# A change to a kernel

A Trainium2 kernel in Tile. Each change is traced through the code before it is run; then its result is given, and at the end why.

## The inputs

From the reference program:

~~~python
D_MODEL = 1024
BATCH = 1
SEQ = 256
DEPTH = 2
D_MIX = D_MODEL
SB_WIDTH = D_MIX // 2
CONV_WIDTH = D_MIX - SB_WIDTH
SB_HEAD_DIM = 64
SB_HEADS = SB_WIDTH // SB_HEAD_DIM
CONV_K = 3
Q_BLOCK = 128
D_FF = 7 * D_MODEL // 2
N_EXPERTS = 8
TOP_K = 2
D_PLE = 256
N_DENSE = (DEPTH + 1) // 2
N_MOE = DEPTH // 2
D_IN_PROJ = 3 * SB_WIDTH + 3 * CONV_WIDTH
EPS = 1e-6
kernel_name = "hybrid_stickbreak_shortconv_moe_ple"
_drawn_inputs = setup_inputs
def setup_inputs(seed: int = 0) -> dict:
    key = jax.random.key(seed)
    ks = jax.random.split(key, 24)
    def nrm(k, shape, scale):
        return jax.random.normal(k, shape, jnp.float32) * scale
    def gain(k, shape):
        return 1.0 + 0.02 * jax.random.normal(k, shape, jnp.float32)
    return {
        "x": nrm(ks[0], (BATCH, SEQ, D_MODEL), 1.0),
        "p": nrm(ks[1], (DEPTH, BATCH, SEQ, D_PLE), 1.0),
        "mix_norm_g": gain(ks[2], (DEPTH, D_MODEL)),
        "w_in": nrm(ks[3], (DEPTH, D_MODEL, D_IN_PROJ), D_MODEL ** -0.5),
        "q_norm_g": gain(ks[4], (DEPTH, SB_HEAD_DIM)),
        "k_norm_g": gain(ks[5], (DEPTH, SB_HEAD_DIM)),
        "conv_w": nrm(ks[6], (DEPTH, CONV_K, CONV_WIDTH), CONV_K ** -0.5),
        "conv_b": nrm(ks[7], (DEPTH, CONV_WIDTH), 0.02),
        "attn_out_g": gain(ks[8], (DEPTH, SB_WIDTH)),
        "conv_out_g": gain(ks[9], (DEPTH, CONV_WIDTH)),
        "w_o": nrm(ks[10], (DEPTH, D_MIX, D_MODEL), D_MIX ** -0.5),
        "ffn_norm_g": gain(ks[11], (DEPTH, D_MODEL)),
        "dense_w1": nrm(ks[12], (N_DENSE, D_MODEL, D_FF), D_MODEL ** -0.5),
        "dense_w3": nrm(ks[13], (N_DENSE, D_MODEL, D_FF), D_MODEL ** -0.5),
        "dense_w2": nrm(ks[14], (N_DENSE, D_FF, D_MODEL), D_FF ** -0.5),
        "router_w": nrm(ks[15], (N_MOE, D_MODEL, N_EXPERTS), D_MODEL ** -0.5),
        "moe_w1": nrm(ks[16], (N_MOE, N_EXPERTS, D_MODEL, D_FF), D_MODEL ** -0.5),
        "moe_w3": nrm(ks[17], (N_MOE, N_EXPERTS, D_MODEL, D_FF), D_MODEL ** -0.5),
        "moe_w2": nrm(ks[18], (N_MOE, N_EXPERTS, D_FF, D_MODEL), D_FF ** -0.5),
        "ple_norm_g": gain(ks[19], (DEPTH, D_MODEL)),
        "ple_gate_w": nrm(ks[20], (DEPTH, D_MODEL, D_MODEL), D_MODEL ** -0.5),
        "ple_proj_w": nrm(ks[21], (DEPTH, D_PLE, D_MODEL), D_PLE ** -0.5),
    }
def setup_inputs(seed=0):
    import zlib
    import numpy as np
    out = dict(_drawn_inputs(seed))
    spreads = {}
    factors = {'q_norm_g': 3.925,
     'k_norm_g': 7.594,
     'attn_out_g': 2.98,
     'conv_out_g': 2.71,
     'ple_norm_g': 29.512,
     'ffn_norm_g': 3.111}
    for name, (base, spread) in spreads.items():
        noise = np.random.default_rng([zlib.crc32(name.encode()), seed]).standard_normal(out[name].shape)
        drawn = base * np.exp(spread * noise) if base else spread * noise
        out[name] = __import__('jax').numpy.asarray(drawn.astype(out[name].dtype))
    for name, factor in factors.items():
        out[name] = (out[name] * factor).astype(out[name].dtype)
    return out
~~~

## The kernel

This version passes the check below. Parts that the changes do not touch are left out, as marked.

~~~python
from contextlib import ExitStack
import concourse.bass as bass
import concourse.tile as tile
from concourse import mybir
from concourse._compat import with_exitstack
F32 = mybir.dt.float32
BF16 = mybir.dt.bfloat16
F32R = mybir.dt.float32r
I32 = mybir.dt.int32
AF = mybir.ActivationFunctionType
ALU = mybir.AluOpType
AX = mybir.AxisListType
PSUM = bass.MemoryType.PSUM
P = 128
D = 1024
S = 256
NT = S // P
KD = D // P
NE = 8
# ... lines 20 to 25 stand in the diff
C_W, C_B = 64, 88
G_Q, G_K = 96, 98
ROUTER = 100
NPAR = 164
C_ID, C_LT, C_GT, C_ONE, C_IOTA, C_E = 0, 128, 256, 384, 512, 640
NCONST = 704
@with_exitstack
def trunk(ctx: ExitStack, tc: tile.TileContext, a, out):
    nc = tc.nc
    pool = lambda name, bufs=1, **k: ctx.enter_context(tc.tile_pool(name=name, bufs=bufs, **k))
    const = pool("const")
    state = pool("state")
    rawp = pool("rawp", 9)
    wp = pool("wp", 3)
    xp = pool("xp", 2)
    small = pool("small", 2)
    junkp = pool("junkp", 1)
    acc = pool("acc", 4, space=PSUM)
    mm = pool("mm", 2, space=PSUM)
    tp = pool("tp", 2, space=PSUM)
    par = const.tile([P, NPAR], F32, name="par")
    nc.scalar.dma_start(par, a["par"])
    cst = const.tile([P, NCONST], F32, name="cst")
    ident = cst[:, C_ID:C_ID + P]
    lt = cst[:, C_LT:C_LT + P]
    gt = cst[:, C_GT:C_GT + P]
    ones = cst[:, C_ONE:C_ONE + P]
    iota = cst[:, C_IOTA:C_IOTA + P]
    elow = cst[:, C_E:C_E + 64].rearrange("p (e f) -> p e f", f=NE)
    mhalf = const.tile([P, 8], F32, name="mhalf")
    nc.vector.memset(mhalf, -0.5)
    gqk = const.tile([P, 2], F32, name="gqk")
    nc.vector.scalar_tensor_tensor(gqk, par[:, G_Q:G_Q + 2], 0.125, par[:, G_K:G_K + 2],
                                   op0=ALU.mult, op1=ALU.mult)
    h = [state.tile([P, D], F32, name=f"h{t}") for t in range(NT)]
    def load(src, w=2048):
# ... lines 62 to 70 stand in the diff
        for i in range(pieces):
            cs = slice(i * n, (i + 1) * n)
# ... lines 73 to 81 stand in the diff
        nc.tensor.matmul(ps, lh, rh, start=False, stop=stop)
    def rstd(dst, ss, n):
        ms = small.tile(list(ss.shape), F32, tag="ms", name="ms")
        nc.vector.tensor_scalar(ms, ss, 1.0 / n, EPS, op0=ALU.mult, op1=ALU.add)
        nc.gpsimd.tensor_tensor(dst, ms, mhalf[:, 0:ss.shape[-1]], op=ALU.pow)
    class TokenRstd:
        def __init__(self):
            self.ss = small.tile([P, 2, NT], F32, tag="ss", name="ss")
            self.r = None
        def part(self, n):
            for t in range(NT):
                junk = junkp.tile([P, 512], BF16, tag="junk", name="junk")
                nc.scalar.activation(junk, h[t][:, n * 512:(n + 1) * 512], AF.Square,
                                     accum_out=self.ss[:, n, t:t + 1])
        def done(self):
            nc.vector.tensor_add(self.ss[:, 0, :], self.ss[:, 0, :], self.ss[:, 1, :])
            self.r = small.tile([P, NT], F32, tag="r", name="r")
            rstd(self.r, self.ss[:, 0, :], D)
    def scaled_split(dh, dl, src, g):
        nc.scalar.activation(dh, src, AF.Identity, scale=g)
        nc.vector.scalar_tensor_tensor(dl, src, g, dh.bitcast(F32), op0=ALU.mult, op1=ALU.subtract)
    def x_tiles():
        return (xp.tile([P, KD, S], F32R, tag="xh", name="xh"),
                xp.tile([P, KD, S], F32R, tag="xl", name="xl"))
    class Transposed:
        def __init__(self, g0):
            self.g0 = g0
            self.h, self.l = x_tiles()
            self.rs = TokenRstd()
        def step(self, k, pl=tp, tag="t"):
            pt = pl.tile([P, 512], F32, tag=tag, name="pt")
            for t in range(NT):
                for kk in range(2):
                    nc.tensor.transpose(pt[:, kk * S + t * P:kk * S + (t + 1) * P],
                                        h[t][:, (k + kk) * P:(k + kk + 1) * P], ident)
            for kk in range(2):
                scaled_split(self.h[:, k + kk, :], self.l[:, k + kk, :], pt[:, kk * S:(kk + 1) * S],
                             par[:, self.g0 + k + kk:self.g0 + k + kk + 1])
        def rest(self):
            self.step(4)
            self.step(6)
            self.rs.part(0)
            self.rs.part(1)
            self.rs.done()
    def run(chunks, between=()):
        between = dict(between)
        for i, c in enumerate(chunks):
# ... lines 129 to 140 stand in the diff
            ts = slice(t * P, (t + 1) * P)
# ... lines 142 to 151 stand in the diff
    def banks(name, pl=acc, tag="acc"):
# ... lines 153 to 173 stand in the diff
            qT, kT = qk[:, 0], qk[:, 1]
            v = a1.tile([P, NT, 512], F32, tag="v", name="v")
            qn = {}
            def tokens_in():
                for t in range(NT):
                    nc.sync.dma_start(h[t], a["x"][t])
                rs.part(0)
                rs.part(1)
                rs.done()
                nc.sync.dma_start(cst, a["cst"])
            def qkv_done(j):
                def done(t, ps):
                    rt = rs.r[:, t:t + 1]
                    if j == 2:
                        nc.scalar.activation(v[:, t, :], ps, AF.Identity, scale=rt)
                        return
                    sq = a1.tile([P, 512], F32, tag="sq", name="sq")
                    nc.scalar.activation(sq, ps, AF.Square, scale=rt)
                    s8 = small.tile([P, NH], F32, tag="s8", name="s8")
                    nc.vector.reduce_sum(s8, sq.rearrange("p (a d) -> p a d", d=DH), axis=AX.X)
                    r8 = small.tile([P, NH], F32, tag="r8", name="r8")
                    rstd(r8, s8, DH)
                    nc.vector.tensor_scalar(r8, r8, rt, None, op0=ALU.mult)
                    n = ap.tile([P, 512], F32, tag="qn", name="qn")
                    nc.vector.tensor_mul(n.rearrange("p (a d) -> p a d", d=DH),
                                         ps.rearrange("p (a d) -> p a d", d=DH),
                                         r8.rearrange("p (a o) -> p a o", o=1).broadcast_to([P, NH, DH]))
                    qn[j, t] = n
                return done
# ... lines 203 to 216 left out
            def spread():
# ... lines 218 to 222 left out
                nc.scalar.copy(rbc, prb[:, 0:S])
                nc.scalar.activation(r2bc, prb[:, 0:S], AF.Square)
            mh, ml = x_tiles()
            sqs = [a1.tile([P, S], F32, tag=f"sqs{i}", name="sqs") for i in range(2)]
            def mixed(i, k, src):
                gcol = (G_ATT, G_CONV)[i] + l * 4 + k
                scaled_split(mh[:, i * 4 + k, :], ml[:, i * 4 + k, :], src, par[:, gcol:gcol + 1])
                if k == 0:
                    nc.scalar.activation(sqs[i], src, AF.Square)
                else:
                    sq = ap.tile([P, S], F32, tag="sqk", name="sqk")
                    nc.scalar.activation(sq, src, AF.Square)
# ... lines 235 to 237 left out
            def scores(i):
                hp, hs = i // 2, slice(i % 2 * DH, (i % 2 + 1) * DH)
# ... lines 240 to 259 left out
                nc.vector.tensor_sub(lb, lb, later[:, 0:384])
                w = ap.tile([P, 3, P], F32, tag="tt", name="w", bufs=4)
                nc.scalar.activation(w.rearrange("p c q -> p (c q)"), lb, AF.Exp)
                nc.gpsimd.tensor_mul(w[:, 0:3:2, :], w[:, 0:3:2, :], mask)
                hd[i] = w
            def values(i):
                hp, hs = i // 2, slice(i % 2 * DH, (i % 2 + 1) * DH)
                w = hd.pop(i)
                if i % 2 == 0:
                    hd["po"] = tp.tile([P, 512], F32, tag="t", name="po")
                po = hd["po"]
                hc = slice(i * DH, (i + 1) * DH)
                nc.tensor.matmul(po[hs, 0:S], v[:, 0, hc], w.rearrange("p c q -> p (c q)")[:, 0:S],
                                 start=True, stop=False)
                nc.tensor.matmul(po[hs, P:S], v[:, 1, hc], w[:, 2, :], start=False, stop=True)
                if i % 2 == 1:
                    mixed(0, hp, po[:, 0:S])
            g = a1.tile([P, 4, S + 2], F32, tag="g", name="g")
            nc.vector.memset(g[:, :, 0:2], 0.0)
# ... lines 279 to 285 stand in the diff
                for k in range(KD):
                    mm3(ps[:, 0:S], wh[:, k, ms], wl[:, k, ms], xh[:, k, :], xl[:, k, :],
                        start=(k == 0), stop=(k == KD - 1))
                if j == 0:
                    nc.vector.tensor_mul(g[:, c, 2:], ps[:, 0:S], r2bc)
                elif j == 1:
                    nc.vector.tensor_mul(g[:, c, 2:], ps[:, 0:S], g[:, c, 2:])
                else:
                    bs = a1.tile([P, S], F32, tag="bs", name="bs")
                    nc.vector.tensor_mul(bs, ps[:, 0:S], rbc)
                    cv = ap.tile([P, S], F32, tag="cv", name="cv")
                    tap = lambda i: par[:, C_W + l * 12 + i * 4 + c:C_W + l * 12 + i * 4 + c + 1]
                    nc.vector.tensor_scalar(cv, g[:, c, 2:], tap(2), par[:, C_B + l * 4 + c:C_B + l * 4 + c + 1],
                                            op0=ALU.mult, op1=ALU.add)
                    for i in (1, 0):
                        nc.vector.scalar_tensor_tensor(cv, g[:, c, i:i + S], tap(i), cv,
                                                       op0=ALU.mult, op1=ALU.add)
                    nc.vector.tensor_mul(cv, cv, bs)
                    mixed(1, c, cv)
            chunks = []
# ... lines 306 to 313 stand in the diff
                    chunks.append(lambda j=j, c=c: conv_chunk(j, c))
            if l:
                put(0, xt.rest)
            else:
                put(1, tokens_in)
            put(5, head_T(0, 0))
            put(6, head_T(0, 1))
            put(8, spread)
            put(9, head_T(1, 0))
            put(10, head_T(1, 1))
            for i in range(NH):
                put(11 + i + 4, lambda i=i: values(i))
                put(11 + i + 2, lambda i=i: weigh(i))
                put(11 + i, lambda i=i: scores(i))
            put(8, lambda: tc.keep_in_program_order(nc.scalar.preload_act_table_set("natural_log_exp_and_others")))
            run(chunks, between)
            rm = [None, None]
            wait = []
            def part_rstd(i):
                pss_ = tp.tile([P, 512], F32, tag="t", name="pss")
                for t in range(NT):
                    nc.tensor.matmul(pss_[:, t:t + 1], sqs[i][:, t * P:(t + 1) * P], ones[:, 0:1],
                                     start=True, stop=True)
                rm[i] = small.tile([P, NT], F32, tag=f"rm{i}", name="rm")
                rstd(rm[i], pss_[:, 0:NT], 512)
                while wait:
                    wait.pop(0)()
            def out_done(i, n):
                def done(t, ps):
                    def add():
                        hn = h[t][:, n * 512:(n + 1) * 512]
                        nc.vector.scalar_tensor_tensor(hn, ps, rm[i][:, t:t + 1], hn, op0=ALU.mult, op1=ALU.add)
                    if rm[i] is None:
                        wait.append(add)
# ... lines 348 to 354 stand in the diff
            c2(); c3()
            part_rstd(1)
            c4(); c5()
            nxt = after()
            c6()
            nxt.step(0)
            c7()
            nxt.step(2)
            return nxt
    def hidden_T(m, fp):
        pt = tp.tile([P, 512], F32, tag="t", name="pt")
        for c in range(4):
            nc.tensor.transpose(pt[:, c * P:(c + 1) * P], m[:, c * P:(c + 1) * P], ident)
        th = fp.tile([P, 4, P], F32R, tag="th", name="th")
        tl = fp.tile([P, 4, P], F32R, tag="tl", name="tl")
        pv = pt.rearrange("p (c q) -> p c q", q=P)
        nc.scalar.copy(th, pv)
        nc.vector.tensor_sub(tl, pv, th.bitcast(F32))
        return th, tl
    def dense(l, xt):
        with tc.tile_pool(name="ffn", bufs=4) as fp:
# ... lines 376 to 382 stand in the diff
                        if accs[t][n] is None:
                            accs[t][n] = acc.tile([P, 512], F32, tag="acc", name="y")
                        th, tl = hts[t]
                        for c in range(2):
                            mm3(accs[t][n], th[:, hf * 2 + c, :], tl[:, hf * 2 + c, :],
                                wh[:, c, ns], wl[:, c, ns],
                                start=(b == 0 and hf == 0 and c == 0),
                                stop=(b == NB - 1 and hf == 1 and c == 1))
            prev = None
            for b in range(NB):
                ss = {}
                ms = {}
                def gate_done(t, ps):
                    ss[t] = fp.tile([P, 512], F32, tag="s", name="s")
                    nc.scalar.activation(ss[t], ps, AF.Silu, scale=xt.rs.r[:, t:t + 1])
                def up_done(t, ps):
# ... lines 399 to 406 stand in the diff
                    nxt = [hidden_T(ms[0], fp)]
                    down(b - 1, 1, prev)
                    nxt.append(hidden_T(ms[1], fp))
                    prev = nxt
                else:
                    prev = [hidden_T(ms[t], fp) for t in range(NT)]
            down(NB - 1, 0, prev)
            down(NB - 1, 1, prev)
            for n in range(2):
                for t in range(NT):
                    hn = h[t][:, n * 512:(n + 1) * 512]
                    nc.vector.tensor_add(hn, hn, accs[t][n])
    class Route:
        def __init__(self, l):
            self.l = l
            self.rs = TokenRstd()
            self.hh = rawp.tile([P, NT, D], F32R, tag="raw", name="hh")
            self.hl = rawp.tile([P, NT, D], F32R, tag="raw", name="hl")
            self.hT = xp.tile([P, KD, S], F32, tag="xh", name="hT")
            self.lg = [mm.tile([P, 512], F32, tag="mm", name="plg") for _ in range(NT)]
            self.rg = const.tile([P, KD, NE], F32, tag="rg", name="rg")
            nc.vector.tensor_mul(self.rg, par[:, ROUTER:ROUTER + 64].rearrange("p (k e) -> p k e", e=NE),
                                 par[:, G_FFN + l * 8:G_FFN + l * 8 + 8]
                                 .rearrange("p (k o) -> p k o", o=1).broadcast_to([P, KD, NE]))
# ... lines 431 to 433 left out
        def half(self, n, t):
# ... lines 435 to 437 left out
            ts = slice(t * P, (t + 1) * P)
            nc.scalar.copy(self.hT[:, n * 4:n * 4 + 2, ts], pt[:, 0:2, :])
# ... lines 440 to 442 left out
        def logits(self, n, t):
            for k in range(n * 4, n * 4 + 4):
                nc.tensor.matmul(self.lg[t][:, 0:NE], self.hT[:, k, t * P:(t + 1) * P], self.rg[:, k, :],
                                 start=(k == 0), stop=(k == KD - 1))
        def parts(self, n):
            cs = slice(n * 512, (n + 1) * 512)
            for t in range(NT):
                nc.scalar.copy(self.hh[:, t, cs], h[t][:, cs])
                nc.vector.tensor_sub(self.hl[:, t, cs], h[t][:, cs], self.hh[:, t, cs].bitcast(F32))
        def choose(self, fill, mp, rp):
            self.mp, self.rp = mp, rp
            sh4 = [P, NT, NE, NE]
            lg = rp.tile([P, NT, NE], F32, tag="lg", name="lg")
            for t in range(NT):
                nc.vector.tensor_copy(lg[:, t, :], self.lg[t][:, 0:NE])
# ... lines 458 to 467 left out
            rank = rp.tile([P, NT, NE], F32, tag="rank", name="rank")
            nc.vector.reduce_sum(rank, big, axis=AX.X)
            sel = mp.tile([P, NT, NE], F32, tag="sel", name="sel")
            selb = rp.tile([P, NT, NE], BF16, tag="selb", name="selb")
            nc.vector.tensor_single_scalar(selb, rank, 1.5, op=ALU.is_lt)
            nc.vector.tensor_single_scalar(sel, rank, 1.5, op=ALU.is_lt)
            pp = tp.tile([P, 512], F32, tag="t", name="ppos")
            ltb, oneb = self.bits[:, 0, :], self.bits[:, 1, :]
            fill[0]()
            nc.tensor.matmul(pp[:, 0:8], ltb, selb[:, 0, :], start=True, stop=True)
            nc.tensor.matmul(pp[:, 8:16], ltb, selb[:, 1, :], start=True, stop=False)
            nc.tensor.matmul(pp[:, 8:16], oneb, selb[:, 0, :], start=False, stop=True)
            nc.tensor.matmul(pp[:, 16:24], oneb, selb[:, 0, :], start=True, stop=False)
            nc.tensor.matmul(pp[:, 16:24], oneb, selb[:, 1, :], start=False, stop=True)
            pos = mp.tile([P, NT, NE], F32, tag="pos", name="pos")
            nc.vector.tensor_copy(pos.rearrange("p t e -> p (t e)"), pp[:, 0:16])
            self.sel, self.pos, self.lgs, self.cnts = sel, pos, lg, pp
            fill[1]()
        def gates(self):
            mp, rp, r, lg = self.mp, self.rp, self.rs.r, self.lgs
            bc = lambda c: c.rearrange("p (t o) -> p t o", o=1).broadcast_to([P, NT, NE])
            self.r = mp.tile([P, NT], F32, tag="rk", name="rk")
# ... lines 490 to 493 left out
            gate = mp.tile([P, NT, NE], F32, tag="gate", name="gate")
# ... lines 495 to 503 left out
            self.cnt = mp.tile([P, 1], I32, tag="cnt", name="cnt")
            nc.vector.tensor_copy(self.cnt, cmax)
            self.gate = gate
    class Gather:
        def __init__(self, rt, pos, es, mp):
            self.rt, self.n, self.mp = rt, len(es), mp
            self.sl = mp.tile([P, NT, self.n, P], F32R, tag="sl", name="sl")
            for t in range(NT):
                for i, e in enumerate(es):
# ... lines 513 to 515 left out
        def step(self, k):
            w = self.n * P
            pt = tp.tile([P, 512], F32, tag="t", name="pg")
            for kk in range(2):
                i = 0
                for t in range(NT):
                    for src in (self.rt.hl, self.rt.hh):
                        nc.tensor.matmul(pt[:, kk * S:kk * S + w], src[:, t, (k + kk) * P:(k + kk + 1) * P],
                                         self.sl[:, t, :, :].rearrange("p i s -> p (i s)"),
                                         start=(i == 0), stop=(i == 2 * NT - 1))
                        i += 1
            for kk in range(2):
                gc = G_FFN + self.rt.l * 8 + k + kk
                scaled_split(self.h[:, k + kk, 0:w], self.l[:, k + kk, 0:w], pt[:, kk * S:kk * S + w],
                             par[:, gc:gc + 1])
        def slots(self, i):
            pt = tp.tile([P, 512], F32, tag="t", name="psl")
            sl = [self.sl[:, t, i, :].bitcast(F32) for t in range(NT)]
            for t in range(NT):
                nc.tensor.transpose(pt[:, t * P:(t + 1) * P], sl[t], ident)
            for t in range(NT):
                nc.tensor.matmul(pt[:, S:S + 1], sl[t], self.rt.r[:, t:t + 1], start=(t == 0), stop=(t == NT - 1))
            slT = self.mp.tile([P, S], F32R, tag="slT", name="slT")
            rk = self.mp.tile([P, 1], F32, tag="rslot", name="rslot")
            nc.vector.tensor_copy(rk, pt[:, S:S + 1])
            nc.vector.tensor_copy(slT, pt[:, 0:S])
            return slT, rk
    def expert_up(ws, b, g, i, rk, fp):
        ts = slice(i * P, (i + 1) * P)
        st = {}
# ... lines 546 to 552 stand in the diff
                    start=(kk == 0), stop=(kk == KD - 1))
            if hf == 1:
                if j == 0:
                    st["s"] = fp.tile([P, 512], F32, tag="s", name="s")
                    nc.scalar.activation(st["s"], st[0], AF.Silu, scale=rk())
                else:
                    st["m"] = fp.tile([P, 512], F32, tag="m", name="m")
                    nc.vector.scalar_tensor_tensor(st["m"], st[1], rk(), st["s"], op0=ALU.mult, op1=ALU.mult)
        return [lambda j=j, hf=hf: chunk(j, hf) for j in range(2) for hf in range(2)], st
    def expert_down(w2, b, ht, ys):
        def chunk(hf):
# ... lines 564 to 570 stand in the diff
                    mm3(ys[n], th[:, hf * 2 + c, :], tl[:, hf * 2 + c, :], wh[:, c, ns], wl[:, c, ns],
                        start=(b == 0 and hf == 0 and c == 0), stop=(b == NB - 1 and hf == 1 and c == 1))
        return [lambda: chunk(0), lambda: chunk(1)]
    def y_split(ys, y, n):
        if not y:
            t = rawp.tile([P, 2, D], F32R, tag="raw", name="y")
            y.extend((t[:, 0], t[:, 1]))
        ns = slice(n * 512, (n + 1) * 512)
        nc.scalar.copy(y[0][:, ns], ys[n])
        nc.vector.tensor_sub(y[1][:, ns], ys[n], y[0][:, ns].bitcast(F32))
    def combine(y, slT, gcol, n):
        ns = slice(n * 512, (n + 1) * 512)
        for t in range(NT):
            pc = tp.tile([P, 512], F32, tag="t", name="pc")
            nc.tensor.matmul(pc, slT[:, t * P:(t + 1) * P], y[1][:, ns], start=True, stop=False)
            nc.tensor.matmul(pc, slT[:, t * P:(t + 1) * P], y[0][:, ns], start=False, stop=True)
            nc.vector.scalar_tensor_tensor(h[t][:, ns], pc, gcol(t), h[t][:, ns], op0=ALU.mult, op1=ALU.add)
    class Moe:
        def __init__(self, rt, m1, mp):
            self.rt, self.m1, self.mp = rt, m1, mp
        def main(self, fill):
            mp, rt = self.mp, self.rt
            col = lambda e: slice(e, e + 1)
# ... lines 594 to 597 left out
            rt.logits(1, 0)
            rt.logits(1, 1)
            rt.parts(1)
            rt.choose(fill[0:2], self.m1, self.m1)
            make = lambda p: Gather(rt, rt.pos, [col(2 * p), col(2 * p + 1)], mp)
            g = {0: make(0)}
            fill[2]()
            g[0].step(0)
            g[0].step(2)
            fill[3]()
            g[0].step(4)
            g[0].step(6)
            rt.rs.part(0)
            rt.rs.part(1)
            rt.rs.done()
            rt.gates()
            ys = {e: [] for e in range(NE)}
            yp = {e: [] for e in range(NE)}
            ht = None
            sT = {}
# ... lines 618 to 627 stand in the diff
                    up[1]()
                    if b == 1 and e:
                        combine(yp[e - 1], sT[e - 1][0], gcol, 0)
                    up[2]()
                    if b == 1 and e:
                        combine(yp[e - 1], sT[e - 1][0], gcol, 1)
                    up[3]()
                    if e % 2 == 1 and e < NE - 1:
                        if b == 2:
                            g[e // 2 + 1] = make(e // 2 + 1)
                        if 3 <= b < 7:
                            g[e // 2 + 1].step((b - 3) * 2)
                    if dn:
                        dn[0]()
                    ht = hidden_T(st["m"], mp)
                    if dn:
                        dn[1]()
                        if pb == NB - 1:
# ... lines 646 to 653 stand in the diff
                combine(yp[e], sT[e][0], lambda t: rt.gate[:, t, col(e)], n)
        def over(self):
            rt, mp = self.rt, self.mp
            pos2 = self.m1.tile([P, NT, NE], F32, tag="pos2", name="pos2")
            nc.vector.tensor_single_scalar(pos2, rt.pos, float(-P), op=ALU.add)
            with tc.For_i(0, NE, 1) as e:
                ce = bass.ds(e, 1)
                g = Gather(rt, pos2, [ce], mp)
                for k in range(0, KD, 2):
                    g.step(k)
                slT, rk = g.slots(0)
                ys, y = [], []
                w = lambda name: (lambda b, hf: a[name][ce, b, hf].rearrange("o p n -> (o p) n"))
                for b in range(NB):
                    up, st = expert_up([w("m_w1"), w("m_w3")], b, g, 0, lambda: rk, mp)
                    run(up)
                    run(expert_down(w("m_w2"), b, hidden_T(st["m"], mp), ys))
                for n in range(2):
                    y_split(ys, y, n)
                    combine(y, slT, lambda t: rt.gate[:, t, ce], n)
    def embedding(l, pp_):
        pp = pp_.tile([P, NT, D], F32, tag="pp", name="pp")
# ... lines 676 to 684 stand in the diff
            ns = slice(n * 512, (n + 1) * 512)
            ps = acc.tile([P, 512], F32, tag="acc", name="ppp")
            for k in range(2):
# ... lines 688 to 694 stand in the diff
                    cs = slice(n * 512 + c * S, n * 512 + (c + 1) * S)
                    sg = p2.tile([P, S], F32, tag="sg", name="sg")
                    nc.scalar.activation(sg, ps[:, c * S:(c + 1) * S], AF.Sigmoid, scale=xt.rs.r[:, t:t + 1])
                    nc.vector.tensor_mul(sg, sg, pp[:, t, cs])
                    if l == 0:
                        nc.vector.tensor_add(h[t][:, cs], h[t][:, cs], sg)
                    else:
                        nc.vector.tensor_add(sg, sg, h[t][:, cs])
                        nc.sync.dma_start(out[t][:, cs], sg)
# ... lines 704 to 710 stand in the diff
            def make():
                res["x"] = nxt()
                res["x"].step(0)
            between[6] = [make]
# ... lines 715 to 721 stand in the diff
            prep, pp = embedding(0, pp_)
            prep[0]()
            prep[1]()
            xt = Transposed(G_PLE)
            xt.step(0)
            prep[2]()
            xt.step(2)
            prep[3]()
            mix = gated_embedding(0, pp, xt, p2, lambda: Transposed(G_MIX + 8))
        rt = mixer(1, mix, lambda: Route(1))
        rt.parts(0)
        with tc.tile_pool(name="moe1", bufs=1) as m1, tc.tile_pool(name="moe2", bufs=2) as mp, \
# ... lines 734 to 752 stand in the diff
    c = np.ascontiguousarray
    def rows(w, kb, nb):
        lead = w.shape[:-2]
        k, n = w.shape[-2:]
        w = w.reshape(*lead, k // (kb * P), kb, P, n // nb, nb)
        i = len(lead)
        w = w.transpose(*range(i), i + 3, i, i + 2, i + 1, i + 4)
        return c(w.reshape(*lead, n // nb, k // (kb * P), P, kb * nb))
    def down(w):
        lead = w.shape[:-2]
        w = w.reshape(*lead, NB, 2, 2, P, D)
        i = len(lead)
        return c(w.transpose(*range(i), i, i + 1, i + 3, i + 2, i + 4).reshape(*lead, NB, 2, P, 2 * D))
    w_in = np.empty((2, 6, 2, P, 2048), np.float32)
    w_in[:, 0:3] = rows(f["w_in"][:, :, 0:1536], 4, 512)
    w_in[:, 3:6] = rows(f["w_in"][:, :, 1536:], 8, 256).reshape(2, 3, 2, P, 2048)
    par = np.empty((P, NPAR), np.float32)
    col = lambda g, n: g.reshape(2, n, P).transpose(2, 0, 1).reshape(P, 2 * n)
    par[:, G_MIX:G_MIX + 16] = col(f["mix_norm_g"], 8)
# ... lines 772 to 779 left out
    par[:, ROUTER:ROUTER + 64] = f["router_w"][0].reshape(8, P, NE).transpose(1, 0, 2).reshape(P, 64)
# ... lines 781 to 787 left out
    e = np.arange(NE)
    cst[:, C_E:C_E + 64] = (e[None, :] < e[:, None]).reshape(1, 64)
    return {
        "x": c(f["x"].reshape(NT, P, D)),
        "xT": c(f["x"].reshape(S, KD, P).transpose(2, 1, 0)),
        "pT": c(f["p"].reshape(2, S, 2, P).transpose(0, 3, 2, 1)),
        "par": par,
        "cst": cst,
        "w_in": w_in,
        "w_o": rows(f["w_o"], 4, 512),
        "w_g": rows(f["ple_gate_w"], 4, 512),
        "w_p": c(f["ple_proj_w"].reshape(2, 2, P, D).transpose(0, 2, 1, 3).reshape(2, P, 2 * D)),
        "d_w1": rows(f["dense_w1"][0], 4, 512),
        "d_w3": rows(f["dense_w3"][0], 4, 512),
        "d_w2": down(f["dense_w2"][0]),
        "m_w1": rows(f["moe_w1"][0], 4, 512),
        "m_w3": rows(f["moe_w3"][0], 4, 512),
        "m_w2": down(f["moe_w2"][0]),
    }
def kernel(**inputs):
# ... lines 808 to 812 left out
    aps = {n: nc.dram_tensor(n, v.shape, mybir.dt.from_np(v.dtype), kind="ExternalInput").ap()
           for n, v in arrays.items()}
    out = nc.dram_tensor("out", (NT, P, D), F32, kind="ExternalOutput").ap()
# ... lines 816 to 818 left out
    return r.results[0]["out"].reshape(1, S, D)
~~~

## The check

Each version is built for the chip and then run in the instruction-level simulator with its race detector on. The run must end, and the outputs must be finite and agree with the reference within bounds. A version can fail by a data race, a semaphore race, a deadlock, NaN or inf, wrong values, a read of memory that it has not written, or a refusal by the build. The simulator fills memory that was never written with NaN and refuses most reads of bytes that still belong to an earlier tile. Tile gives a tile its slot at its first write; tiles of one tag take their slots in the order in which the code first writes them, while other ready work may be reordered; a deadlock over slots is found when the kernel is built.

## Change 1, to the kernel above

~~~diff
--- before.py
+++ after.py
@@ -20,6 +20,7 @@
 NH = 8
 DH = 64
 NB = 7
+AHEAD = 3
 EPS = 1e-6
 G_MIX, G_FFN, G_PLE = 0, 16, 32
 G_ATT, G_CONV = 48, 56
@@ -62,9 +63,7 @@
         raw = rawp.tile([P, w], F32, tag="raw", name="raw")
         nc.sync.dma_start(raw, src)
         return raw
-    grain = [4]
-    def split(raw, w=2048, pieces=None):
-        pieces = grain[0] if pieces is None else pieces
+    def split(raw, w=2048, pieces=1):
         wh = wp.tile([P, w], F32R, tag="wh", name="wh")
         wl = wp.tile([P, w], F32R, tag="wl", name="wl")
         n = w // pieces
@@ -73,9 +72,48 @@
             nc.scalar.copy(wh[:, cs], raw[:, cs])
             nc.vector.tensor_sub(wl[:, cs], raw[:, cs], wh[:, cs].bitcast(F32))
         return wh, wl
-    def weights(src, n, raw=None):
-        wh, wl = split(load(src) if raw is None else raw)
-        return wh.rearrange("p (k n) -> p k n", n=n), wl.rearrange("p (k n) -> p k n", n=n)
+    plan = []
+    for l in range(2):
+        plan += [(a["w_in"][l, j, hf], 512 if j < 3 else S) for j in range(6) for hf in range(2)]
+        plan += [(a["w_o"][l, n, i], 512) for i in range(2) for n in range(2)]
+        emb = [(a["w_p"][l], D)]
+        if l == 1:
+            plan += emb
+        for e in range(1 if l == 0 else NE):
+            up = [a[n] if l == 0 else a[n][e] for n in (("d_w1", "d_w3") if l == 0 else ("m_w1", "m_w3"))]
+            dn = a["d_w2"] if l == 0 else a["m_w2"][e]
+            plan += [[(w[b, hf], 512) for w in up for hf in range(2)] + [(dn[b, hf], D) for hf in range(2)]
+                     for b in range(NB)]
+        if l == 0:
+            plan += emb
+        plan += [(a["w_g"][l, n, hf], 512) for n in range(2) for hf in range(2)]
+    flat = []
+    late = []
+    for i, x in enumerate(plan):
+        if isinstance(x, list):
+            flat += x[:4] + late
+            late = x[4:]
+            if i + 1 == len(plan) or not isinstance(plan[i + 1], list):
+                flat += late
+                late = []
+        else:
+            flat.append(x)
+    plan = flat
+    ready = []
+    used = [0]
+    def prepare(upto):
+        while len(ready) < min(upto, len(plan)):
+            src, n = plan[len(ready)]
+            w = src.shape[-1]
+            ready.append([x.rearrange("p (k n) -> p k n", n=n) for x in split(load(src, w), w)])
+    def weights(src=None, n=None):
+        if src is not None:
+            return [x.rearrange("p (k n) -> p k n", n=n) for x in split(load(src))]
+        i = used[0]
+        used[0] += 1
+        prepare(i + AHEAD)
+        w, ready[i] = ready[i], None
+        return w
     def mm3(ps, lh, ll, rh, rl, start, stop):
         nc.tensor.matmul(ps, ll, rh, start=start, stop=False)
         nc.tensor.matmul(ps, lh, rl, start=False, stop=False)
@@ -129,12 +167,12 @@
             c()
             for f in between.get(i, ()):
                 f()
-    def gemm_tokens(xh, xl, srcs, k0s, pss, done=None, raw=None):
+    def gemm_tokens(xh, xl, k0s, pss, done, srcs=None):
         chunks = []
         held = {}
         def chunk(i, t):
             if t == 0:
-                held[i] = weights(srcs[i], 512, raw if i == 0 else None)
+                held[i] = weights(*((srcs[i], 512) if srcs is not None else ()))
             if i == 0 and t == 0:
                 held["ps"] = pss()
             wh, wl = held[i]
@@ -142,10 +180,10 @@
             for k in range(4):
                 kk = k0s[i] + k
                 mm3(held["ps"][t], xh[:, kk, ts], xl[:, kk, ts], wh[:, k, :], wl[:, k, :],
-                    start=(i == 0 and k == 0), stop=(i == len(srcs) - 1 and k == 3))
-            if i == len(srcs) - 1 and done is not None:
+                    start=(i == 0 and k == 0), stop=(i == len(k0s) - 1 and k == 3))
+            if i == len(k0s) - 1:
                 done(t, held["ps"][t])
-        for i in range(len(srcs)):
+        for i in range(len(k0s)):
             for t in range(NT):
                 chunks.append(lambda i=i, t=t: chunk(i, t))
         return chunks
@@ -153,21 +191,25 @@
         return lambda: [pl.tile([P, 512], F32, tag=tag, name=name) for _ in range(NT)]
     def mixer(l, xt, after):
         with tc.tile_pool(name="att", bufs=2) as ap, tc.tile_pool(name="att1", bufs=1) as a1:
-            first = None
             if l == 0:
                 xh, xl = x_tiles()
                 rs = TokenRstd()
-                first = rawp.tile([P, 2048], F32, tag="raw", name="raw")
+                raw = rawp.tile([P, 4, 512], F32, tag="raw", name="raw")
+                xr = rawp.tile([P, KD, S], F32, tag="raw", name="xr")
+                wh = wp.tile([P, 4, 512], F32R, tag="wh", name="wh")
+                wl = wp.tile([P, 4, 512], F32R, tag="wl", name="wl")
+                ready.append((wh, wl))
+                src = plan[0][0].rearrange("p (k n) -> p k n", n=512)
                 nc.sync.dma_start(par, a["par"])
-                xr = rawp.tile([P, KD, S], F32, tag="raw", name="xr")
-                for i in range(2):
-                    ks = slice(i * 2, i * 2 + 2)
-                    nc.sync.dma_start(xr[:, ks, :], a["xT"][:, ks, :])
-                    cs = slice(i * 1024, (i + 1) * 1024)
-                    nc.sync.dma_start(first[:, cs], a["w_in"][0, 0, 0][:, cs])
+                for k in range(0, 4, 2):
+                    nc.sync.dma_start(xr[:, k:k + 2, :], a["xT"][:, k:k + 2, :])
+                    nc.sync.dma_start(raw[:, k:k + 2, :], src[:, k:k + 2, :])
                 nc.sync.dma_start(xr[:, 4:8, :], a["xT"][:, 4:8, :])
                 for k in range(KD):
                     scaled_split(xh[:, k, :], xl[:, k, :], xr[:, k, :], par[:, G_MIX + k:G_MIX + k + 1])
+                    if k < 4:
+                        nc.scalar.copy(wh[:, k, :], raw[:, k, :])
+                        nc.vector.tensor_sub(wl[:, k, :], raw[:, k, :], wh[:, k, :].bitcast(F32))
             else:
                 xh, xl, rs = xt.h, xt.l, xt.rs
             qk = rawp.tile([P, 2, 4, S], F32, tag="raw", name="qk")
@@ -279,7 +321,7 @@
             held = {}
             def conv_chunk(j, c):
                 if c % 2 == 0:
-                    held["w"] = weights(a["w_in"][l, 3 + j, c // 2], S)
+                    held["w"] = weights()
                 wh, wl = held["w"]
                 ps = mm.tile([P, 512], F32, tag="mm", name="pu")
                 ms = slice(c % 2 * P, (c % 2 + 1) * P)
@@ -306,8 +348,7 @@
             between = {}
             put = lambda i, f: between.setdefault(i, []).append(f)
             for j in range(3):
-                cs = gemm_tokens(xh, xl, [a["w_in"][l, j, 0], a["w_in"][l, j, 1]], (0, 4), banks("pj"), qkv_done(j),
-                                 first if j == 0 else None)
+                cs = gemm_tokens(xh, xl, (0, 4), banks("pj"), qkv_done(j))
                 chunks += cs
             for j in range(3):
                 for c in range(4):
@@ -348,7 +389,7 @@
                     else:
                         add()
                 return done
-            part = lambda i, n: gemm_tokens(mh, ml, [a["w_o"][l, n, i]], (i * 4,), banks("po"), out_done(i, n))
+            part = lambda i, n: gemm_tokens(mh, ml, (i * 4,), banks("po"), out_done(i, n))
             (c0, c1), (c2, c3), (c4, c5), (c6, c7) = part(0, 0), part(0, 1), part(1, 0), part(1, 1)
             c0(); c1()
             part_rstd(0)
@@ -376,7 +417,7 @@
             xh, xl = xt.h, xt.l
             accs = [[None] * 2 for _ in range(NT)]
             def down(b, hf, hts):
-                wh, wl = weights(a["d_w2"][b, hf], D)
+                wh, wl = weights()
                 for n in range(2):
                     ns = slice(n * 512, (n + 1) * 512)
                     for t in range(NT):
@@ -399,8 +440,8 @@
                     ms[t] = fp.tile([P, 512], F32, tag="m", name="m")
                     nc.vector.scalar_tensor_tensor(ms[t], ps, xt.rs.r[:, t:t + 1], ss[t],
                                                    op0=ALU.mult, op1=ALU.mult)
-                c1 = gemm_tokens(xh, xl, [a["d_w1"][b, 0], a["d_w1"][b, 1]], (0, 4), banks("p1", mm, "mm"), gate_done)
-                c3 = gemm_tokens(xh, xl, [a["d_w3"][b, 0], a["d_w3"][b, 1]], (0, 4), banks("p3", mm, "mm"), up_done)
+                c1 = gemm_tokens(xh, xl, (0, 4), banks("p1", mm, "mm"), gate_done)
+                c3 = gemm_tokens(xh, xl, (0, 4), banks("p3", mm, "mm"), up_done)
                 run(c1 + c3, {0: [xt.rest]} if b == 0 else ())
                 if prev is not None:
                     down(b - 1, 0, prev)
@@ -546,7 +587,7 @@
         def chunk(j, hf):
             if hf == 0:
                 st[j] = mm.tile([P, 512], F32, tag="mm", name="pe")
-            wh, wl = weights(ws[j](b, hf), 512)
+            wh, wl = weights(*((ws[j](b, hf), 512) if ws else ()))
             for k in range(4):
                 kk = hf * 4 + k
                 mm3(st[j], g.h[:, kk, ts], g.l[:, kk, ts], wh[:, k, :], wl[:, k, :],
@@ -564,7 +605,7 @@
             if b == 0 and hf == 0:
                 ys.extend(acc.tile([P, 512], F32, tag="acc", name="y") for _ in range(2))
             th, tl = ht
-            wh, wl = weights(w2(b, hf), D)
+            wh, wl = weights(*((w2(b, hf), D) if w2 else ()))
             for n in range(2):
                 ns = slice(n * 512, (n + 1) * 512)
                 for c in range(2):
@@ -618,10 +659,9 @@
             for e in range(NE):
                 gcol = lambda t, e=e - 1: rt.gate[:, t, col(e)]
                 for b in range(NB):
-                    ws = [lambda b, hf, n=n: a[n][e, b, hf] for n in ("m_w1", "m_w3")]
-                    up, st = expert_up(ws, b, g[e // 2], e % 2, lambda: sT[e][1], mp)
+                    up, st = expert_up(None, b, g[e // 2], e % 2, lambda: sT[e][1], mp)
                     pe_, pb = (e, b - 1) if b else (e - 1, NB - 1)
-                    dn = expert_down(lambda b, hf: a["m_w2"][pe_, b, hf], pb, ht, ys[pe_]) if pe_ >= 0 else ()
+                    dn = expert_down(None, pb, ht, ys[pe_]) if pe_ >= 0 else ()
                     up[0]()
                     if b == 0:
                         sT[e] = g[e // 2].slots(e % 2)
@@ -646,8 +686,7 @@
                             y_split(ys[pe_], yp[pe_], 0)
                             y_split(ys[pe_], yp[pe_], 1)
             e = NE - 1
-            dn = expert_down(lambda b, hf: a["m_w2"][e, b, hf], NB - 1, ht, ys[e])
-            grain[0] = 4
+            dn = expert_down(None, NB - 1, ht, ys[e])
             run(dn)
             for n in range(2):
                 y_split(ys[e], yp[e], n)
@@ -676,9 +715,12 @@
         st = {}
         def go(t, n):
             if not st:
-                st["p"] = [w.rearrange("p (k n) -> p k n", n=S)
-                           for w in split(load(a["pT"][l].rearrange("p k s -> p (k s)"), 2 * S), 2 * S, 1)]
-                st["w"] = weights(a["w_p"][l], D)
+                raw = load(a["pT"][l].rearrange("p k s -> p (k s)"), 2 * S)
+                st["p"] = [pp_.tile([P, 2, S], F32R, tag=n, name=n) for n in ("ph", "pl")]
+                ph, pl = [x.rearrange("p k s -> p (k s)") for x in st["p"]]
+                nc.scalar.copy(ph, raw)
+                nc.vector.tensor_sub(pl, raw, ph.bitcast(F32))
+                st["w"] = weights()
             ph, pl = st["p"]
             wh, wl = st["w"]
             ts = slice(t * P, (t + 1) * P)
@@ -688,7 +730,7 @@
                 mm3(ps, ph[:, k, ts], pl[:, k, ts], wh[:, k, ns], wl[:, k, ns], start=(k == 0), stop=(k == 1))
             nc.scalar.copy(pp[:, t, ns], ps)
         return [lambda t=t, n=n: go(t, n) for t in range(NT) for n in range(2)], pp
-    def gated_embedding(l, pp, xt, p2, nxt=None):
+    def gated_embedding(l, pp, xt, p2, nxt=None, src=None):
         def done(n):
             def f(t, ps):
                 for c in range(2):
@@ -704,7 +746,7 @@
             return f
         c = []
         for n in range(2):
-            c += gemm_tokens(xt.h, xt.l, [a["w_g"][l, n, 0], a["w_g"][l, n, 1]], (0, 4), banks("pgate"), done(n))
+            c += gemm_tokens(xt.h, xt.l, (0, 4), banks("pgate"), done(n), None if src is None else [src[n, 0], src[n, 1]])
         between = {0: [xt.rest]}
         res = {}
         if nxt is not None:
@@ -715,7 +757,7 @@
             between[7] = [lambda: res["x"].step(2)]
         run(c, between)
         return res.get("x")
-    with tc.manual_schedule(engines={mybir.EngineType.PE}):
+    with tc.manual_schedule(engines={mybir.EngineType.PE, mybir.EngineType.Activation, mybir.EngineType.DVE}):
         ffn = mixer(0, None, lambda: Transposed(G_FFN))
         dense(0, ffn)
         with tc.tile_pool(name="ple", bufs=1) as pp_, tc.tile_pool(name="ple2", bufs=4) as p2:
@@ -734,19 +776,17 @@
                 tc.tile_pool(name="ple2", bufs=4) as p2:
             prep, pp = embedding(1, m1)
             moe = Moe(rt, m1, mp)
-            grain[0] = 1
             moe.main(prep)
-            def last():
+            def last(src=None):
                 xt = Transposed(G_PLE + 8)
                 xt.step(0)
                 xt.step(2)
-                gated_embedding(1, pp, xt, p2)
+                gated_embedding(1, pp, xt, p2, None, src)
             n = nc.values_load(rt.cnt[0:1, 0:1], min_val=0, max_val=S)
             last()
             with tc.If(n > P):
-                grain[0] = 1
                 moe.over()
-                last()
+                last(a["w_g"][1])
 def _layout(inp):
     import numpy as np
     f = {k: np.asarray(v) for k, v in inp.items()}
~~~

### Trace

1. The hunks in order.
 - `AHEAD = 3` is a new constant.
 - `split` loses `grain` and works in one piece on tags "wh"/"wl" of `wp` (3 slots).
 - `plan`, `flat`, `ready`, `prepare` and `weights` are new: one global list of weight blocks, prepared ahead on tags "raw", "wh" and "wl".
 - `gemm_tokens` takes its weights from the plan, or from `srcs` when given.
 - In `mixer(0)` the first block is split by hand into `ready[0]`.
 - `conv_chunk`, the `w_o` parts, `dense`, `expert_up` and `expert_down` drop their sources.
 - `embedding` puts the split `pT` into `ph`/`pl` in `pp_`.
 - `gated_embedding` and `last` gain `src`.
 - `manual_schedule` adds Activation and DVE.

2. Does the plan's order match the order of use in layer 0?
 - `w_in`: the plan gives j 0..5, hf 0..1. The q/k/v chunks take (j,0),(j,1). `conv_chunk` calls `weights()` at c=0 and c=2, matching the old index `c // 2`, with n = S for j≥3.
 - `w_o`: the plan has i outer, n inner, source `[l, n, i]`. `part(0,0), part(0,1), part(1,0), part(1,1)` has the same order, since c0, c2, c4, c6 make the calls.
 - Dense: `flat += x[:4] + late` gives up0, up1, dn0, up2, dn1, … up6, dn5, and then the flush gives dn6. The code runs `c1 + c3`, then `down(b - 1, 0/1)`, with block 6 after the loop. Equal at first, middle and last trips.
 - Then `emb`, then four `w_g` blocks, as used by `prep[0]` and `gated_embedding`.

3. Layer 1: `emb` precedes the experts, and `prep[0]` runs as `fill[0]` inside `choose`, before any `expert_up`. Within the experts `late` is carried over from e to e+1, because consecutive entries are lists. The loop makes up[0..3], then `dn[0]`, `dn[1]` for `(e - 1, NB - 1)` when b=0. The last `run(dn)` takes the flushed pair, and the first `last()` takes the four `w_g`. Inside the `If`, `over` passes two arguments and `last(a["w_g"][1])` passes explicit sources, so the exhausted plan is never indexed there.

4. Shapes. Every planned source ends in 2048, `w_p` included (2·1024), so `n` = 512, 256 or 1024 gives k = 4, 8 or 2, which each user's loop covers. The comprehension `for n in ("ph", "pl")` has its own scope, so `go`'s `n` survives for `ns`. The trunk-level names `l`, `e`, `n` are shadowed by parameters or loop variables where the printed functions use them.

5. Can three `wp` slots carry AHEAD 3 once ACT, DVE and PE all run in program order?
 - Use 0: `ready` holds block 0, and `prepare(3)` splits 1 and 2. Three slots, none reused.
 - Use 1: `prepare(4)` splits 3 into block 0's slot. Both t chunks of block 0 are already emitted, so for its slot the ACT copy waits only for earlier work.
 - In general block i+2 takes the slot of i-1, so every reader of i-1 should be emitted before use i. This holds for gemm chunks, conv (both c before the next load), down (all n and t inside the call) and experts.
 - The long holder is `w_p`: `st["w"]` serves four `go` calls. In layer 0 only Transposed steps come between them; in layer 1 only routing and `Gather` steps do. No call of `weights` falls inside either span.
 - In the `If`, `split` takes new slots with everything planned already consumed. No slot cycle is found.

6. Fixed DVE/ACT order could expose other tags whose live tiles exceed their slots.
 - "qn", 2 slots: (0,0) at chunk 2, (0,1) at 3, (1,0) at 6, (1,1) at 7. `head_T(0, 0)` follows chunk 5 and `head_T(0, 1)` follows chunk 6, each before the tile that needs its slot.
 - "acc", 4 slots: `part(0,0)` and `part(0,1)` fill four; the deferred adds run in `part_rstd(0)`, before `part(1,0)`. In MoE, `ys[e-1]` is split at b=0 and the new `ys` begins at b=1.
 - "xh": g[1] is written while g[0] is in use, two slots; g[2] waits until e=3, after g[0] is done.
 - "th" in `mp`: the new `ht` is written between `dn[0]` and `dn[1]`, two live. In dense, three live of four.
 - "raw", 9 slots: each planned load is followed at once by its split. In MoE `hh`, `hl` and one `y` stay besides them.
 - "t" with `pp` kept until `gates`: each `pg` is read before the next, so the other slot can cycle out of the free pool.
 - "tt": the lines of `scores` and `weigh` are partly left out, so that count is not settled here.

7. The hand-split first block: `par`, `xr` and `raw` are loaded on sync before `scaled_split` reads them. `raw[:, 0:2]` and `raw[:, 2:4]` cover all four k, and `wh`/`wl` are written for k<4 inside the loop. `xr` 4:8 is loaded before k reaches 4. All 16 KiB of the two weight tiles are written before chunk 0.

8. Space grows by `ph` and `pl`, 2·256·4 = 2048 bytes each. Printed global tiles: constants about 3.8 KB, `h` 8192, raw 73,728, wp 49,152, xp 32,768, junk 1024, small about 0.4 KB, near 169,100. MoE adds `mp` 2·11,296 = 22,592, `p2` 4096, and `m1` 8192 + 4096 + about 500. That comes to about 208,600 bytes of about 208 KiB (224 less 16 KiB, as the Trainium skill's SBUF page gives it). About 4.4 KB remains for left-out tiles: `bits` is 512 if kept in the shape used, and each [2,8,8] rank temporary is 512. The full total cannot be formed; the printed lines fit, with some risk.

9. New operands: `nc.scalar.copy(ph, raw)` and the DVE subtract read and write SBUF only; the matmuls read F32R parts as before. Each PSUM tile still has its consumers emitted after its writer, and Tile generates the waits, so fixing the order removes none.

10. Weighing: plan order, slot lifetimes and first writes all agree. The riskiest access is the ACT copy of block i+2 into the slot of i-1; `prepare(i + AHEAD)`, called only once i-1's readers are emitted, closes it. What remains is SBUF room in the MoE scope and the unseen attention lines. A pass is forecast.

Verdict before the run: it passes the check (chance of passing: 77 in 100).

### Result

The version passed the check.

## Why change 1 passed

A near version deadlocked:

~~~text
DeadlockException: Deadlock detected!
Tile wh_4125 (needed by I-4127, InstTensorCopy from kernel.py::72) is waiting for a slot of tag 'wh' (without tag= or offset=, a tile's tag is its name) of pool 'wp' (bufs=3); all of that tag's slots are held by wh_3960, wh_4005, wh_4119.
Tile raw_4393 (needed by I-4394, InstDMACopy from kernel.py::64) is waiting for a slot of tag 'raw' (without tag= or offset=, a tile's tag is its name) of pool 'rawp' (bufs=9); all of that tag's slots are held by hh_3993, hl_3994, raw_4123, raw_4258, raw_4285, raw_4306, raw_4324, raw_4354, raw_4372.
If the tiles on a line above must be live at the same time, raise bufs= for their tag or give some of them another tag.
[cut]
~~~

From that version to this one:

~~~diff
--- before.py
+++ after.py
@@ -77,5 +77,5 @@
         plan += [(a["w_in"][l, j, hf], 512 if j < 3 else S) for j in range(6) for hf in range(2)]
         plan += [(a["w_o"][l, n, i], 512) for i in range(2) for n in range(2)]
-        emb = [(a["pT"][l].rearrange("p k s -> p (k s)"), S), (a["w_p"][l], D)]
+        emb = [(a["w_p"][l], D)]
         if l == 1:
             plan += emb
@@ -716,5 +716,9 @@
         def go(t, n):
             if not st:
-                st["p"] = weights()
+                raw = load(a["pT"][l].rearrange("p k s -> p (k s)"), 2 * S)
+                st["p"] = [pp_.tile([P, 2, S], F32R, tag=n, name=n) for n in ("ph", "pl")]
+                ph, pl = [x.rearrange("p k s -> p (k s)") for x in st["p"]]
+                nc.scalar.copy(ph, raw)
+                nc.vector.tensor_sub(pl, raw, ph.bitcast(F32))
                 st["w"] = weights()
             ph, pl = st["p"]
~~~

The easiest place to break was the weight ring. `wp` has three "wh" slots, and `prepare(i + AHEAD)` with `AHEAD = 3` splits block i+2 when block i is taken. By that count, the ring is safe if a block's readers are all emitted before the third later split, that is, before the next `weights` call.

The near version put `pT` in the plan. `st["p"] = weights()` and `st["w"] = weights()` then ran back to back, so the second call split a block into `pT`'s slot while four `go` calls still had to read it. The message shows this: wh_4125 waits while wh_3960, wh_4005 and wh_4119 hold all three slots, likely `pT`, `w_p` and the block after. `hh_3993` places it in layer 1.

ACT and DVE keep program order, so the blocked copy holds up later work. The last `go` follows `g[0].step` on PE, whose selections depend on `pos`, copied later on DVE. The wait on raw_4393 likely follows from the same stall, with loads piling up unsplit.

Now `ph` and `pl` are tiles of `pp_`, and `emb` holds only `w_p`. One `weights` call is made, its lookahead takes, in layer 1, the slot of the last `w_o` block, and the next call comes after the fourth `go`. The slot count comes from the code, the slot wait from the message.

On a chip. No chip run of this version is shown, and a pass in the simulator leaves that open.

The trace in hindsight. The forecast was right. Step 5 decided it: it named `w_p` as the long holder and found that "No call of `weights` falls inside either span".

Step 1 is false in "`weights` are new": `def weights(src, n, raw=None)` stood before and was rewritten. It is also false that `expert_up` and `expert_down` drop their sources: both still take them, `over` still passes them, and only `main` passes `None`. Step 6 misleads in "fill four; the deferred adds run in `part_rstd(0)`": that call precedes `c2(); c3()`, so two tiles wait for deferred adds, and those of `part(0,1)` are added at once.

The space sum recounts to about 208,600 bytes, leaving about 4.4 KB. The build settles that the whole fits, and that the "tt" count, resting on left-out lines, causes no deadlock.

To carry over. When a lookahead ring of weight tiles is put under fixed engine order, count for each block whether all its readers are emitted before the call that splits into its slot. Where a reader of a block kept across several callbacks and a second `weights` call depends on work behind the blocked copy, a further slot or a tile outside the ring cures it.
